# A change to a kernel

A Trainium2 kernel in Tile. Each change is traced through the code before it is run; then its result is given, and at the end why.

## The reference

~~~python
import jax
import jax.numpy as jnp
from jax import lax
import numpy as np
D_MODEL = 1024
BATCH = 1
SEQ = 2048
DEPTH = 1
CHUNK = 64
HEAD_DIM = 64
D_RWKV = 512
D_ATT = 512
D_MIX = D_RWKV + D_ATT
N_RWKV_HEADS = D_RWKV // HEAD_DIM
N_ATT_HEADS = D_ATT // HEAD_DIM
LORA_W = 64
LORA_A = 64
N_LEFT_CHUNKS = 8
BAND = (N_LEFT_CHUNKS + 1) * CHUNK
REL_CLIP = 128
N_REL = CHUNK + REL_CLIP
RMS_EPS = 1e-6
GN_EPS = 64e-5
D_SHIFT = 4 * D_RWKV + LORA_W + LORA_A
D_IN = D_SHIFT + 4 * D_ATT
kernel_name = 'hybrid_rwkv7_chunkattn_adaln_trunk'
def rms_norm(x, g):
    x32 = x.astype(jnp.float32)
    y = x32 * lax.rsqrt(jnp.mean(x32 * x32, axis=-1, keepdims=True) + RMS_EPS)
    return y.astype(x.dtype) * g
def token_shift(p, mu):
    prev = jnp.pad(p, ((0, 0), (1, 0), (0, 0)))[:, :-1]
    return p + mu * (prev - p)
def rwkv7_step(state, inp):
    r_t, w_t, k_t, v_t, a_t, b_t = inp
    sa = jnp.einsum('bhij,bhj->bhi', state, a_t)
    state = state * w_t[:, :, None, :] + sa[..., None] * b_t[:, :, None, :] + v_t[..., None] * k_t[:, :, None, :]
    y = jnp.einsum('bhij,bhj->bhi', state, r_t)
    return state, y
def rwkv7_mix(ps, w0, w2, a0, a2, k_k, k_a, r_k, lnx_g, lnx_b):
    b_, s_, _ = ps.shape
    f32 = jnp.float32
    r, k, v, g, wd, ad = jnp.split(ps, [D_RWKV, 2 * D_RWKV, 3 * D_RWKV, 4 * D_RWKV, 4 * D_RWKV + LORA_W], axis=-1)
    w_log = -jax.nn.softplus(-(w0 + jnp.tanh(wd) @ w2).astype(f32)) - 0.5
    decay = jnp.exp(-jnp.exp(w_log))
    a = jax.nn.sigmoid((a0 + ad @ a2).astype(f32))
    heads = lambda t: t.astype(f32).reshape(b_, s_, N_RWKV_HEADS, HEAD_DIM)
    r, k, v, decay, a = heads(r), heads(k), heads(v), heads(decay), heads(a)
    kk = k * k_k.astype(f32).reshape(N_RWKV_HEADS, HEAD_DIM)
    kk = kk / jnp.maximum(jnp.sqrt(jnp.sum(kk * kk, axis=-1, keepdims=True)), 1e-12)
    k = k * (1.0 + (a - 1.0) * k_a.astype(f32).reshape(N_RWKV_HEADS, HEAD_DIM))
    seq_first = lambda t: jnp.moveaxis(t, 1, 0)
    state0 = jnp.zeros((b_, N_RWKV_HEADS, HEAD_DIM, HEAD_DIM), f32)
    _, y = lax.scan(rwkv7_step, state0, (seq_first(r), seq_first(decay), seq_first(k), seq_first(v), seq_first(-kk), seq_first(kk * a)))
    y = jnp.moveaxis(y, 0, 1)
    mean = jnp.mean(y, axis=-1, keepdims=True)
    yc = y - mean
    y = yc * lax.rsqrt(jnp.mean(yc * yc, axis=-1, keepdims=True) + GN_EPS)
    y = y.reshape(b_, s_, D_RWKV) * lnx_g.astype(f32) + lnx_b.astype(f32)
    bonus = jnp.sum(r * k * r_k.astype(f32), axis=-1, keepdims=True) * v
    y = y + bonus.reshape(b_, s_, D_RWKV)
    return y.astype(ps.dtype), g
def chunk_band_attention(q, k, v, q_g, k_g, rel_bias):
    b_, s_, _ = q.shape
    nc = s_ // CHUNK
    pad = N_LEFT_CHUNKS * CHUNK
    def heads(t):
        return t.reshape(b_, s_, N_ATT_HEADS, HEAD_DIM).transpose(0, 2, 1, 3)
    q = heads(rms_norm(q.reshape(b_, s_, N_ATT_HEADS, HEAD_DIM), q_g).reshape(b_, s_, D_ATT))
    k = heads(rms_norm(k.reshape(b_, s_, N_ATT_HEADS, HEAD_DIM), k_g).reshape(b_, s_, D_ATT))
    v = heads(v)
    qc = q.reshape(b_, N_ATT_HEADS, nc, CHUNK, HEAD_DIM)
    def band(t):
        tp = jnp.pad(t, ((0, 0), (0, 0), (pad, 0), (0, 0))).reshape(b_, N_ATT_HEADS, nc + N_LEFT_CHUNKS, CHUNK, HEAD_DIM)
        return jnp.concatenate([tp[:, :, i:i + nc] for i in range(N_LEFT_CHUNKS + 1)], axis=3)
    kb, vb = band(k), band(v)
    s = jnp.einsum('bhnqd,bhnkd->bhnqk', qc, kb).astype(jnp.float32) * (HEAD_DIM ** -0.5)
    dist = jnp.arange(CHUNK)[:, None] + pad - jnp.arange(BAND)[None, :]
    rel_idx = jnp.clip(dist, -(CHUNK - 1), REL_CLIP) + (CHUNK - 1)
    bias = rel_bias[:, rel_idx].astype(jnp.float32)
    valid = (jnp.arange(nc)[:, None] * CHUNK + jnp.arange(BAND)[None, :] - pad) >= 0
    s = s + bias[None, :, None]
    s = jnp.where(valid[None, None, :, None, :], s, -1e30)
    p = jax.nn.softmax(s, axis=-1).astype(v.dtype)
    o = jnp.einsum('bhnqk,bhnkd->bhnqd', p, vb)
    return o.reshape(b_, N_ATT_HEADS, s_, HEAD_DIM).transpose(0, 2, 1, 3).reshape(b_, s_, D_ATT)
def setup_inputs(seed: int = 0) -> dict:
    key = jax.random.key(seed)
    ks = jax.random.split(key, 22)
    n = lambda i, shape: jax.random.normal(ks[i], shape, jnp.float32)
    L = DEPTH
    return {
        'x': n(0, (BATCH, SEQ, D_MODEL)),
        'c': n(1, (BATCH, D_MODEL)),
        'norm_g': 1.0 + 0.1 * n(2, (L, D_MODEL)),
        'w_ada': n(3, (L, D_MODEL, 3 * D_MODEL)) * (0.5 * D_MODEL ** -0.5),
        'b_ada': 0.02 * n(4, (L, 3 * D_MODEL)),
        'w_in': n(5, (L, D_MODEL, D_IN)) * (D_MODEL ** -0.5),
        'mu_shift': jax.random.uniform(ks[6], (L, D_SHIFT), jnp.float32),
        'w0': -1.0 + 0.5 * n(7, (L, D_RWKV)),
        'w2': n(8, (L, LORA_W, D_RWKV)) * (0.5 * LORA_W ** -0.5),
        'a0': 0.5 * n(9, (L, D_RWKV)),
        'a2': n(10, (L, LORA_A, D_RWKV)) * (0.5 * LORA_A ** -0.5),
        'k_k': 0.85 + 0.05 * n(11, (L, D_RWKV)),
        'k_a': 1.0 + 0.05 * n(12, (L, D_RWKV)),
        'r_k': 0.1 * n(13, (L, N_RWKV_HEADS, HEAD_DIM)),
        'lnx_g': 1.0 + 0.1 * n(14, (L, D_RWKV)),
        'lnx_b': 0.02 * n(15, (L, D_RWKV)),
        'q_norm_g': 1.0 + 0.1 * n(16, (L, HEAD_DIM)),
        'k_norm_g': 1.0 + 0.1 * n(17, (L, HEAD_DIM)),
        'rel_bias': 0.5 * n(18, (L, N_ATT_HEADS, N_REL)),
        'w_out': n(19, (L, D_MIX, D_MODEL)) * (D_MIX ** -0.5),
    }
def reference(x, c, norm_g, w_ada, b_ada, w_in, mu_shift, w0, w2, a0, a2, k_k, k_a, r_k, lnx_g, lnx_b, q_norm_g, k_norm_g, rel_bias, w_out):
    c_act = jax.nn.silu(c)
    for l in range(DEPTH):
        mod = c_act @ w_ada[l] + b_ada[l]
        shift, scale, gate = jnp.split(mod, 3, axis=-1)
        h = rms_norm(x, norm_g[l]) * (1.0 + scale[:, None, :]) + shift[:, None, :]
        proj = h @ w_in[l]
        ps = token_shift(proj[..., :D_SHIFT], mu_shift[l])
        pa = proj[..., D_SHIFT:]
        y_r, g_r = rwkv7_mix(ps, w0[l], w2[l], a0[l], a2[l], k_k[l], k_a[l], r_k[l], lnx_g[l], lnx_b[l])
        q, ka, va, g_a = jnp.split(pa, 4, axis=-1)
        y_a = chunk_band_attention(q, ka, va, q_norm_g[l], k_norm_g[l], rel_bias[l])
        y = jnp.concatenate([y_r * jax.nn.silu(g_r), y_a * jax.nn.silu(g_a)], axis=-1)
        x = x + gate[:, None, :] * (y @ w_out[l])
    return x
_drawn_inputs = setup_inputs
def setup_inputs(seed=0):
    import zlib
    import numpy as np
    out = dict(_drawn_inputs(seed))
    spreads = {}
    factors = {'b_ada': 4.614,
     'w2': 5.488,
     'k_k': 40.344,
     'k_a': 7.012,
     'lnx_g': 5.127,
     'lnx_b': 27.27,
     'q_norm_g': 8.0,
     'k_norm_g': 8.0,
     'rel_bias': 8.0}
    for name, (base, spread) in spreads.items():
        noise = np.random.default_rng([zlib.crc32(name.encode()), seed]).standard_normal(out[name].shape)
        drawn = base * np.exp(spread * noise) if base else spread * noise
        out[name] = jnp.asarray(drawn.astype(out[name].dtype))
    for name, factor in factors.items():
        out[name] = (out[name] * factor).astype(out[name].dtype)
    return out
~~~

## The kernel

This version passes the check below. Parts that the changes do not touch are left out, as marked.

~~~python
import math
from contextlib import ExitStack, nullcontext
import numpy as np
import concourse.bass as bass
import concourse.tile as tile
from concourse import mybir
F32 = mybir.dt.float32
F32R = mybir.dt.float32r
BF16 = mybir.dt.bfloat16
AF = mybir.ActivationFunctionType
ALU = mybir.AluOpType
AX = mybir.AxisListType
PSUM = bass.MemoryType.PSUM
DRAM = bass.MemoryType.DRAM
# ... lines 15 to 20 stand in the diff
NP = 4
TA = 512
TR = 256
NCB = TR // 64
C0 = math.exp(-0.5)
BIG = 1e30
SC = {}
_o = 0
for _n, _w in [("ng", 8), ("bada", 24), ("mu", 17), ("w0", 4), ("a0", 4), ("kk", 4), ("ka", 4),
               ("rk", 4), ("lg", 4), ("lb", 4), ("qg", 1), ("kg", 1), ("rbc", 8), ("c", 8)]:
    SC[_n] = (_o, _o + _w)
    _o += _w
NSC = _o
PN = 3
I0, I1 = 0.02, 0.3
HB = 2
# ... lines 37 to 47 stand in the diff
NCP = CS["ma"][0]
def consts():
    c = np.zeros((P, NCS), np.float32)
    a = lambda n: c[:, CS[n][0]:CS[n][1]]
    a("ident")[:] = np.eye(P)
    s = np.arange(P)[:, None] % 64
    t = np.arange(P)[None, :]
    a("mq")[:] = np.where(t < 64, s <= t, s < t - 64)
# ... lines 56 to 61 stand in the diff
    return c
def body(tc, nc, x, xT, wi, wadaT, wadaG, wo, sc, cst, bx, w2, a2, cb, eyes, outT):
    ctx = ExitStack()
    with ctx:
        pool = lambda name, st=ctx, **k: st.enter_context(tc.tile_pool(name=name, **k))
        cp = pool("cp", bufs=1)
        dp = pool("dp", bufs=1, space=DRAM)
        wx = pool("wx", bufs=2)
        psp = pool("psp", bufs=2, space=PSUM)
        y_d = dp.tile([NP, P, S], F32, name="y_d")
        ar_d = dp.tile([NP, P, 2 * S], F32, name="ar_d")
        kb_d = dp.tile([NP, P, 2 * S], F32, name="kb_d")
        bv_d = dp.tile([NP, P, S], F32, name="bv_d")
        v_d = dp.tile([NP, P, S], F32, name="v_d")
        sg_d = dp.tile([NP, P, S], F32, name="sg_d")
        sct = cp.tile([P, NSC], F32, name="sct")
        nc.sync.dma_start(out=sct, in_=sc)
        cs = cp.tile([P, NCP], F32, name="cs")
        nc.sync.dma_start(out=cs, in_=cst[:, 0:NCP])
        col = lambda n, i: sct[:, SC[n][0] + i:SC[n][0] + i + 1]
        cols = lambda n: sct[:, SC[n][0]:SC[n][1]]
        C = lambda n: cs[:, CS[n][0]:CS[n][1]]
        ident = C("ident")
# ... lines 85 to 90 left out
        nhalf = cp.tile([P, 16], F32, name="nhalf")
        nc.gpsimd.memset(nhalf, -0.5)
        one = cp.tile([P, 1], F32, name="one")
        nc.gpsimd.memset(one, 1.0)
        def sub(eng, out, full, hi):
            eng.tensor_tensor(out=out, in0=full, in1=hi.bitcast(F32), op=ALU.subtract)
        ld1 = [None]
        def split_half(src, q):
            return split(src[:, q * 512:(q + 1) * 512])
        def split(src):
            raw = wx.tile([P, 512], F32, name="raw", tag="raw", bufs=3)
            ld1[0] = nc.sync.dma_start(out=(raw if len(src.shape) == 2 else raw.rearrange("p (a b) -> p a b", b=src.shape[2])), in_=src)
            hi = wx.tile([P, 512], F32R, name="whi", tag="whi", bufs=3)
            nc.scalar.copy(out=hi, in_=raw)
            lo = wx.tile([P, 512], F32R, name="wlo", tag="wlo", bufs=3)
            sub(nc.gpsimd, lo, raw, hi)
            return hi, lo
        def gemm_k(ps, w, h, k, kw, first, last):
            (wh, wl), (hh, hl) = w, h
            f = slice(kw * P, kw * P + P)
            nc.tensor.matmul(ps, lhsT=wh[:, f], rhs=hh[:, k, :], start=first, stop=False)
            nc.tensor.matmul(ps, lhsT=wh[:, f], rhs=hl[:, k, :], start=False, stop=False)
            nc.tensor.matmul(ps, lhsT=wl[:, f], rhs=hh[:, k, :], start=False, stop=last)
        def gemm(ps, src, h):
            ws = [split_half(src, q) for q in range(2)]
            for k in range(KT):
                gemm_k(ps, ws[k // 4], h, k, k % 4, k == 0, k == KT - 1)
        modv = cp.tile([P, 24], F32, name="modv")
        wcall = cp.tile([P, NP, S // 64], F32, name="wcall")
        def mod_part(wp, sil, ms):
            for m in ms:
                w = wp.tile([P, D], F32, name="wada", bufs=7)
                nc.sync.dma_start(out=w, in_=wadaT[m])
                nc.vector.tensor_tensor_reduce(out=w, in0=w, in1=sil, scale=1.0, scalar=0.0, op0=ALU.mult, op1=ALU.add,
# ... lines 125 to 132 stand in the diff
    xa_d = dp.tile([KT, P, S], F32, name="xa_d")
    yr_d = dp.tile([NP, P, S], F32, name="yr_d")
    rq = pool("rq", e["ctx"], bufs=1, side="right", reuse_waits="tile")
    NB = S // TR
    l_d = dp.tile([NB, NCB * 2 * 8, 32, 32], F32, name="l_d")
    xt_d = dp.tile([NB, NCB * 2 * 8, 32, 32], F32, name="xt_d")
    blk_st = {}
    late = [None]
    def home(b, first):
        return late[0] if b % 3 == 2 else first
    def load2(name, src, b):
        o = home(b, ra).tile([P, NP, NCB, 2, 64], F32, name=f"{name}{b % 3}", bufs=1)
        nc.sync.dma_start(out=o.rearrange("p k a b c -> p k (a b c)"),
                          in_=src[:, :, 2 * b * TR:2 * (b + 1) * TR].rearrange("k p t -> p k t"))
        return o
    def diag(b, q, blk):
        o = 64 - 64 * q + 32 * blk
        g = blk_st[b]["g"].rearrange("p c (k q) t -> p q (c k) t", q=2)
        return g[o:o + 32, q, :, 64 + 32 * blk:96 + 32 * blk]
    def dview(d, b, q, blk):
        return d[b].rearrange("(k q h) s t -> k q s h t", k=2, q=2)[blk, q]
    def prefetch(b):
        blk_st[b] = dict(ar=load2("ar", ar_d, b), kb=load2("kb", kb_d, b))
    def qchunk(b, c, psa):
        s_ = blk_st[b]
        ar, kb = s_["ar"], s_["kb"]
        if c == 0:
            s_["g"] = home(b, rq).tile([P, NCB, 8, P], F32, name=f"g{b % 3}", bufs=1)
        g = s_["g"]
        pqs = [psa("ps_q").rearrange("p (a b) -> p a b", b=P) for _ in range(2)]
        with tc.manual_schedule(engines=PE_ONLY):
            for i in range(4):
                for q in range(2):
                    hr = slice(64 * q, 64 * q + 64)
                    nc.tensor.matmul(pqs[q][:, i, :], lhsT=kb[hr, i, c, :, :].rearrange("p a b -> p (a b)"),
                                     rhs=ar[hr, i, c, :, :], start=(i == 0), stop=(i == 3))
        for q in range(2):
            nc.vector.tensor_tensor(out=g[:, c, q::2, :], in0=pqs[q], in1=C("mq").unsqueeze(1).broadcast_to([P, 4, P]), op=ALU.mult)
        if c == NCB - 1:
            for blk in range(2):
                for q in range(2):
                    nc.sync.dma_start(out=dview(l_d, b, q, blk), in_=diag(b, q, blk))
    def qmat(b, psa):
        prefetch(b)
        for c in range(NCB):
            qchunk(b, c, psa)
            yield
    def inv(b):
        lt = rq.tile([P, 32, 32], F32, name="lt", bufs=1)
        xt = rq.tile([P, 16, 32], F32, name="xtt", bufs=1)
        nc.sync.dma_start(out=xt.rearrange("p a b -> p (a b)"), in_=eyes)
# ... lines 184 to 189 stand in the diff
            nc.vector.tensor_tensor(out=pv_, in0=xt[:, 0:nj, s].unsqueeze(2).broadcast_to([P, nj, nt]),
                                    in1=lt[:, s, s + 1:32].unsqueeze(1).broadcast_to([P, nj, nt]), op=ALU.mult)
            nc.vector.tensor_tensor(out=xt[:, 0:nj, s + 1:32], in0=xt[:, 0:nj, s + 1:32], in1=pv_, op=ALU.add)
            yield
        for q in range(2):
            nc.sync.dma_start(out=xt_d[b, :, q::2, :], in_=xt[64 * q:64 * q + 64])
# ... lines 196 to 225 stand in the diff
def run(*items):
    N = 60
    done = [0] * len(items)
    for i in range(1, N + 1):
        for j, (g, n, f0, f1) in enumerate(items):
            want = int(n * min(1.0, max(0.0, (i / N - f0) / (f1 - f0))) + 1e-6)
            while done[j] < want:
                next(g, None)
                done[j] += 1
def drain(g):
    for _ in g:
        pass
def phase_a(tc, nc, e):
    x, xT, wi, bx, cst, cb, wadaG, w2, a2 = (e[k] for k in ("x", "xT", "wi", "bx", "cst", "cb", "wadaG", "w2", "a2"))
    C, col, cols, ident, derived = (e[k] for k in ("C", "col", "cols", "ident", "derived"))
    g1, modv, wcall, nhalf, psp, wx, pool, one = (e[k] for k in ("g1", "modv", "wcall", "nhalf", "psp", "wx", "pool", "one"))
    y_d, ar_d, kb_d, bv_d, v_d, sg_d = (e[k] for k in ("y_d", "ar_d", "kb_d", "bv_d", "v_d", "sg_d"))
    gemm, gemm_k, split, mod_part, sub, ld1 = (e[k] for k in ("gemm", "gemm_k", "split", "mod_part", "sub", "ld1"))
    st = ExitStack()
    with st:
        ap = pool("ap", st, bufs=1)
        ps_t = pool("ps_t", st, bufs=3, space=PSUM)
# ... lines 248 to 256 left out
        def TT(o, i0, i1, eng=nc.vector):
            eng.tensor_tensor(out=o, in0=i0, in1=i1, op=ALU.mult)
        def TS(eng, o, i, a, b):
            eng.tensor_scalar(out=o, in0=i, scalar1=a, scalar2=b, op0=ALU.mult, op1=ALU.add)
# ... lines 261 to 266 left out
        def load_x(b):
            ss = ap.tile([P, 8], F32, name="ss", bufs=2)
            for i in range(8):
                xt = ap.tile([P, 512], F32, name="xt", tag="xt", bufs=2)
# ... lines 271 to 275 left out
        def load_x0():
# ... lines 277 to 286 left out
            ps = pst("ps_ss")
# ... lines 288 to 338 left out
        first = [psp.tile([P, 512], F32, name=f"ps_first{i}", tag="pj") for i in range(2)] + [pst("ps_first2"), pst("ps_first3")]
# ... lines 340 to 371 left out
        for src in (w2, a2):
# ... lines 373 to 376 left out
            hi, lo = (ap.tile([P, 512], F32R, name=f"lw{len(lws)}{i}") for i in range(2))
# ... lines 378 to 383 left out
        bones = ap.tile([P, P], F32R, name="bonesr")
# ... lines 385 to 391 left out
        ma, mb = mab[:, 0:384], mab[:, 384:640]
# ... lines 393 to 397 left out
                nc.tensor.matmul(sm[o, j:j + 2], lhsT=sq[:, i * 64:(i + 1) * 64], rhs=C("bo2"), start=True, stop=True)
# ... lines 399 to 401 left out
        def proj(b, p, h, hold):
# ... lines 403 to 409 left out
            def gm(j):
                if b + p == 0:
                    return first[j]
                ps = psp.tile([P, 512], F32, name="ps_qkvg", tag="pj")
                gemm(ps, wi[17 + 4 * j + p], h)
                return ps
            for j in range(2):
                ps = gm(j)
# ... lines 418 to 426 left out
            ps = gm(2)
# ... lines 428 to 430 left out
            rq = ap.tile([P, 16], F32, name="rq", bufs=2)
# ... lines 432 to 475 left out
        def attn(b, p, hold):
# ... lines 477 to 488 left out
            for u in range(2):
# ... lines 490 to 493 left out
                for hh_ in range(2):
                    for v in range(2):
# ... lines 496 to 516 left out
                        for lo in range(0, nk, 3):
                            hi = min(nk, lo + 3)
# ... lines 519 to 538 left out
                for h2 in range(2):
                    hr = slice(64 * h2, 64 * h2 + 64)
# ... lines 541 to 547 left out
        def shift(b, ft, h, out):
            ps = psp.tile([P, 512], F32, name="ps_r", tag="pj")
# ... lines 550 to 558 left out
        def rproj(b, p, h):
            tsl = slice(b * TA, b * TA + TA)
            tsl2 = slice(2 * b * TA, 2 * b * TA + 2 * TA)
            if p == 0:
                lo = W("lora")
# ... lines 564 to 566 left out
                for q in range(2):
                    hr = slice(64 * q, 64 * q + 64)
                    hi = lor[0][q][0:64]
# ... lines 570 to 597 left out
            nc.vector.tensor_tensor_scan(sig, C("scan"), sig, 0.0, ALU.mult, ALU.add)
# ... lines 599 to 622 left out
            for q in range(2):
                hr = slice(64 * q, 64 * q + 64)
# ... lines 625 to 635 left out
            pb = psm("ps_b")
            for i in range(2):
                nc.tensor.matmul(pb, lhsT=bones, rhs=rks[i], start=(i == 0), stop=(i == 1))
            bv = r1
# ... lines 640 to 645 left out
        def gate():
# ... lines 647 to 650 left out
            for hf in range(2):
                acc = W("gacc")
                for k in range(KT):
                    w = wx.tile([P, 512], F32, name="raw", tag="raw", bufs=3)
# ... lines 655 to 659 left out
                    if k % 2 == 1:
                        yield
                ps = pst("ps_gate")
                for m in range(4):
                    nc.tensor.matmul(ps[:, m:m + 1], lhsT=acc[:, m * P:(m + 1) * P], rhs=one, start=True, stop=True)
                o = 16 + 4 * hf
                nc.vector.tensor_tensor(out=modv[:, o:o + 4], in0=ps[:, 0:4], in1=cols("bada")[:, o:o + 4], op=ALU.add)
                yield
        nblk = S // TA
        std = [(f"p{p} r{p}", "-1" if p == 0 else str(p - 1)) for p in range(NP)]
        prev = None
        for b in range(nblk):
            h = h0 if b == 0 else build_h(b, rb_next)
            holds = [[] for _ in range(NP)]
            jobs = {f"p{p}": (proj(b, p, h, holds[p]), 4) for p in range(NP)}
            jobs.update({f"r{p}": (rproj(b, p, h), 9) for p in range(NP)})
            att = {str(p): attn(b, p, holds[p]) for p in range(NP)}
            att["-1"] = prev
            for u, (gj, aj) in enumerate(std if b + 1 < nblk else LAST):
                if b + 1 == nblk and aj == "3":
                    kst.close()
                    ra = pool("ra", e["ctx"], bufs=1, side="right", reuse_waits="tile")
                if u == 1 and b + 1 < nblk:
                    with (tc.issue_after(ld1[0].ins) if b == 0 else nullcontext()):
                        rb_next = load_x(b + 1)
                gj = [jobs[n] for n in gj.split()]
                aj = [att[n] for n in aj.split() if att[n] is not None]
                g, a = seq(*(t[0] for t in gj)), seq(*aj)
                gt = gate() if (b, u) == GU else iter(())
                run((g, sum(t[1] for t in gj) + EX, 0, 1), (a, 8 * len(aj), F0, F1), (gt, 10, G0, G1))
                drain(gt)
                drain(a)
                drain(g)
            prev = att[str(NP - 1)]
            if b + 1 < nblk:
                for _ in range(NPRE):
                    next(prev)
        late = [jobs[n] for n in LATE.split()]
        ast.close()
# ... lines 699 to 713 stand in the diff
    st = ExitStack()
    with st:
        rp = pool("rp", st, bufs=1, reuse_waits="tile")
        q_["late"][0] = rp
        ps_m = pool("ps_mr", st, bufs=2, space=PSUM, reuse_waits="tile")
# ... lines 719 to 729 stand in the diff
            b, c = divmod(n, NCB)
            s_ = blk_st[b]
            return s_["ar"][:, :, c], s_["kb"][:, :, c], s_["g"][:, c]
        def state_keys(n):
            kb = of(n)[1]
            pk = psm("ps_kt")
            for p in range(NP):
                nc.tensor.transpose(pk[:, p * P:(p + 1) * P], kb[:, p].rearrange("p a b -> p (a b)"), ident)
# ... lines 738 to 765 stand in the diff
                a = 64 - 64 * q
                nc.scalar.copy(out=t1s[n][a + 32:a + 64], in_=pms[q][a + 32:a + 64])
        def merge2(n):
            g = of(n)[2]
            pms = [psm(f"ps_mh{q}")[:, 0:128].rearrange("p (a b) -> p a b", b=32) for q in range(2)]
            for i in range(4):
                for q in range(2):
                    a = 64 - 64 * q
                    nc.tensor.matmul(pms[q][a:a + 32, i, :], lhsT=t1s[n][a + 32:a + 64, i, :], rhs=g[a + 32:a + 64, 2 * i + q, 96:128],
                                     start=(i == 0), stop=(i == 3))
            for q in range(2):
                a = 64 - 64 * q
                nc.scalar.copy(out=g[a:a + 32, q::2, 96:128], in_=pms[q][a:a + 32])
        def from_values(n):
            g = of(n)[2]
            pys[n] = [ps_y.tile([P, NP, 64], F32, name=f"ps_py{q}", tag=f"y{q}") for q in range(2)]
            for i in range(NP):
                for q, (hr, ho) in enumerate(HALVES):
# ... lines 784 to 795 stand in the diff
            pus = [ps_u.tile([P, NP, 64], F32, name=f"ps_u{q}", tag="u") for q in range(2)]
# ... lines 797 to 813 stand in the diff
            yr = slice(64 * (n % 2), 64 * (n % 2) + 64)
            for i in range(NP):
                for q, (hr, _) in enumerate(HALVES):
                    nc.tensor.matmul(pys[n][q][hr, i, :], lhsT=ar[hr, i, 0, :], rhs=z[hr, i, :], start=(i == 0), stop=False)
            for i in range(NP):
                for q, (hr, _) in enumerate(HALVES):
                    nc.tensor.matmul(pys[n][q][hr, i, :], lhsT=g[:, 2 * i + q, 0:64], rhs=uvs[n][:, 2 * i + q, :],
# ... lines 821 to 943 stand in the diff
    fm = lambda v: v.reshape(-1, P).T
    x = f["x"][0]
    wt = lambda w: w.reshape(KT, P, -1, P).transpose(2, 1, 0, 3).reshape(-1, P, D)
    rb = f["rel_bias"][0]
    dup = lambda v: np.concatenate([v, v])[:, None]
    parts = {
        "ng": fm(f["norm_g"][0]), "bada": fm(f["b_ada"][0]), "mu": fm(f["mu_shift"][0]), "w0": fm(f["w0"][0]),
        "a0": fm(f["a0"][0]), "kk": fm(f["k_k"][0]), "ka": fm(f["k_a"][0]), "rk": fm(f["r_k"][0].reshape(-1)),
        "lg": fm(f["lnx_g"][0]), "lb": fm(f["lnx_b"][0]), "qg": dup(f["q_norm_g"][0]), "kg": dup(f["k_norm_g"][0]),
        "c": fm(f["c"][0]), "rbc": np.broadcast_to(rb[:, 191], (P, 8)),
    }
    dist = 128 + np.arange(P)[:, None] - np.arange(256)[None, :]
    idx = np.clip(dist, -63, 128) + 63
    return {
        "x": x.reshape(16, P, D), "xT": x.T.reshape(KT, P, S), "wi": wt(f["w_in"][0]), "wadaT": f["w_ada"][0].T.reshape(24, P, D)[:16], "wadaG": f["w_ada"][0][:, 2 * D:].reshape(KT, P, D),
        "wo": wt(f["w_out"][0]), "sc": np.concatenate([parts[n] for n in SC], axis=1), "cst": consts(),
        "cb": np.broadcast_to(f["c"][0], (P, D)), "bx": rb[:, idx].transpose(1, 0, 2), "w2": f["w2"][0], "a2": f["a2"][0],
        "eyes": np.repeat(np.eye(32, dtype=np.float32).reshape(16, 2, 32).transpose(1, 0, 2).reshape(2, 512), 64, axis=0),
    }
def kernel(**inputs):
    import concourse.bacc as bacc
    from concourse.bass_utils import run_bass_kernel_spmd as run
    nc = bacc.Bacc("TRN2", target_bir_lowering=False, num_devices=1)
    arrays, args = {}, {}
    for n, v in layout(inputs).items():
        v = np.ascontiguousarray(v)
        arrays["in_" + n] = v
        args[n] = nc.dram_tensor("in_" + n, v.shape, mybir.dt.from_np(v.dtype), kind="ExternalInput").ap()
    args["outT"] = nc.dram_tensor("out_0", _OUT, F32, kind="ExternalOutput").ap()
    with tile.TileContext(nc, **TCARGS) as tc:
        body(tc, nc, **args)
    r = run(nc, [arrays], core_ids=[0])
    o = np.asarray(r.results[0]["out_0"])
    return np.ascontiguousarray(o.reshape(D, S).T).reshape(1, S, D)
~~~

## The check

Each version is built for the chip and then run in the instruction-level simulator with its race detector on. The run must end, and the outputs must be finite and agree with the reference within bounds. A version can fail by a data race, a semaphore race, a deadlock, NaN or inf, wrong values, a read of memory that it has not written, or a refusal by the build. The simulator fills memory that was never written with NaN and refuses most reads of bytes that still belong to an earlier tile. Tile gives a tile its slot at its first write; tiles of one tag take their slots in the order in which the code first writes them, while other ready work may be reordered; a deadlock over slots is found when the kernel is built.

## Change 1, to the kernel above

~~~diff
--- before.py
+++ after.py
@@ -15,6 +15,7 @@
 P = 128
 TCARGS = dict(schedule_with_timeline_sim=True)
 PE_ONLY = {mybir.EngineType.PE}
+PINNED = {mybir.EngineType.PE, mybir.EngineType.DVE, mybir.EngineType.Activation}
 S = 2048
 D = 1024
 KT = D // P
@@ -37,11 +38,10 @@
 EX = 0
 LAST, LATE = [("p0 r0", "-1"), ("p1 r1", "0"), ("p2", "1"), ("p3 r2", "2"), ("", "3")], "r3"
 G0, G1, GU, A0 = 0, 1, (1, 3), 0
-N0, FS = 26, [24] * 7 + [60]
 F0, F1, NPRE = 0.01, 0.97, 1
 CS = {}
 _o = 0
-for _n, _w in [("ident", 128), ("mq", 128), ("bo2", 2), ("scan", TA), ("ma", 384), ("mb", 256), ("bones", 128)]:
+for _n, _w in [("ident", 128), ("mq", 128), ("bo2", 2), ("scan", TA), ("ma", 384), ("mb", 256), ("bones", 128), ("cen", 128)]:
     CS[_n] = (_o, _o + _w)
     _o += _w
 NCS = _o
@@ -56,6 +56,7 @@
     blk = (np.arange(P)[:, None] // 64 == np.arange(P)[None, :] // 64)
     a("bones")[:] = blk
     a("bo2")[:] = blk[:, ::64]
+    a("cen")[:] = np.eye(P) - blk / 64.0
     a("ma")[64:, 0:64] = BIG
     a("mb")[:64, 192:] = BIG
     a("scan")[:] = (np.arange(TA) % 64 != 0)
@@ -125,8 +126,8 @@
                                                accum_out=modv[:, m:m + 1])
                 nc.vector.tensor_tensor(out=modv[:, m:m + 1], in0=modv[:, m:m + 1], in1=col("bada", m), op=ALU.add)
         g1 = derived(8)
-        q, att0 = phase_a(tc, nc, locals())
-        phase_r(tc, nc, locals(), q, att0)
+        q = phase_a(tc, nc, locals())
+        phase_r(tc, nc, locals(), q)
 def q_setup(tc, nc, e, ra):
     eyes, pool, dp, C, ar_d, kb_d, y_d = (e[k] for k in ("eyes", "pool", "dp", "C", "ar_d", "kb_d", "y_d"))
     wo, xT, outT, psp, modv, split_half, gemm_k, sub = (e[k] for k in ("wo", "xT", "outT", "psp", "modv", "split_half", "gemm_k", "sub"))
@@ -184,6 +185,7 @@
         for q in range(2):
             nc.sync.dma_start(out=lt[64 * q:64 * q + 64], in_=l_d[b])
         pd = rq.tile([P, 512], F32, name="pd", bufs=1)
+        yield
         for s in range(31):
             nj, nt = s // 2 + 1, 31 - s
             pv_ = pd[:, 0:nj * nt].rearrange("p (a b) -> p a b", b=nt)
@@ -196,30 +198,29 @@
         for blk in range(2):
             for q in range(2):
                 nc.sync.dma_start(out=diag(b, q, blk), in_=dview(xt_d, b, q, blk))
-    def output(b, half, t0=0, n=512):
-        tsl = slice(b * 512 + t0, b * 512 + t0 + n)
-        src, dst, y = (xT, xa_d, y_d) if half else (xa_d, outT, yr_d)
+    def output(b, half):
+        tsl = slice(b * 512, b * 512 + 512)
         yh, yl = [], []
         for k in range(4):
-            r = rq.tile([P, 512], F32, name="yraw", bufs=2)[:, 0:n]
-            nc.sync.dma_start(out=r, in_=y[k, :, tsl])
-            yh.append(ra.tile([P, 512], F32R, name=f"yh{k}", bufs=1)[:, 0:n])
+            r = rq.tile([P, 512], F32, name="yraw", bufs=4)
+            nc.sync.dma_start(out=r, in_=y_d[k, :, tsl])
+            yh.append(ra.tile([P, 512], F32R, name=f"yh{k}", bufs=1))
             nc.scalar.copy(out=yh[k], in_=r)
-            yl.append(ra.tile([P, 512], F32R, name=f"yl{k}", bufs=1)[:, 0:n])
+            yl.append(ra.tile([P, 512], F32R, name=f"yl{k}", bufs=1))
             sub(nc.gpsimd, yl[k], r, yh[k])
         for m in range(KT):
             w = split_half(wo[m], half)
-            xt = rq.tile([P, 512], F32, name="xres", bufs=3)[:, 0:n]
-            nc.sync.dma_start(out=xt, in_=src[m, :, tsl])
-            ps = psp.tile([P, 512], F32, name="ps_out", tag="pj")[:, 0:n]
+            xt = rq.tile([P, 512], F32, name="xres", bufs=3)
+            nc.sync.dma_start(out=xt, in_=xT[m, :, tsl])
+            ps = psp.tile([P, 512], F32, name="ps_out", tag="pj")
             for k in range(4):
                 gemm_k(ps, w, (yh[k].unsqueeze(1), yl[k].unsqueeze(1)), 0, k, k == 0, k == 3)
                 if k < 3:
                     yield
             nc.vector.scalar_tensor_tensor(out=xt, in0=ps, scalar=modv[:, 16 + m:17 + m], in1=xt, op0=ALU.mult, op1=ALU.add)
-            nc.gpsimd.dma_start(out=dst[m, :, tsl], in_=xt)
-            yield
-    return dict(xa_d=xa_d, yr_d=yr_d, ra=ra, prefetch=prefetch, st=blk_st, qchunk=qchunk, qmat=qmat, inv=inv, output=output, late=late)
+            nc.gpsimd.dma_start(out=xa_d[m, :, tsl], in_=xt)
+            yield
+    return dict(xa_d=xa_d, yr_d=yr_d, y_d=y_d, rq=rq, ra=ra, prefetch=prefetch, st=blk_st, qchunk=qchunk, qmat=qmat, inv=inv, output=output, late=late)
 def seq(*gs):
     for g in gs:
         yield from g
@@ -699,15 +700,16 @@
         q = q_setup(tc, nc, e, ra)
         att0 = q["output"](0, 1)
         gs = seq(*(t[0] for t in late)), seq(q["qmat"](0, pst), q["inv"](0), q["qmat"](1, pst))
-        run((gs[0], 9 * len(late), 0, 1), (gs[1], 40, 0, 1), (att0, N0, A0, 1))
+        run((gs[0], 9 * len(late), 0, 1), (gs[1], 41, 0, 1), (att0, 32, A0, 1))
         for g in gs:
             drain(g)
-        return q, att0
-def phase_r(tc, nc, e, q_, att0):
+        drain(att0)
+        return q
+def phase_r(tc, nc, e, q_):
     C, col, ident = (e[k] for k in ("C", "col", "ident"))
-    nhalf, pool, wcall = (e[k] for k in ("nhalf", "pool", "wcall"))
-    bv_d, v_d, sg_d, wo, outT, wx, psp, modv = (e[k] for k in ("bv_d", "v_d", "sg_d", "wo", "outT", "wx", "psp", "modv"))
-    xa_d, yr_d, ra, blk_st, output = (q_[k] for k in ("xa_d", "yr_d", "ra", "st", "output"))
+    nhalf, pool, wcall, sub, gemm_k = (e[k] for k in ("nhalf", "pool", "wcall", "sub", "gemm_k"))
+    bv_d, v_d, sg_d, wo, xT, cst, outT, wx, psp, modv = (e[k] for k in ("bv_d", "v_d", "sg_d", "wo", "xT", "cst", "outT", "wx", "psp", "modv"))
+    xa_d, yr_d, y_d, rq, ra, blk_st = (q_[k] for k in ("xa_d", "yr_d", "y_d", "rq", "ra", "st"))
     NB, NCH = S // TR, S // 64
     LO, HI = slice(0, 64), slice(64, 128)
     HALVES = ((LO, HI), (HI, LO))
@@ -719,11 +721,10 @@
         ps_y = pool("ps_y", st, bufs=1, space=PSUM, reuse_waits="tile")
         ps_u = pool("ps_u", st, bufs=2, space=PSUM, reuse_waits="tile")
         psm = lambda name: ps_m.tile([P, 512], F32, name=name, tag="m")
-        pinned = lambda: tc.manual_schedule(engines=PE_ONLY)
         bc = lambda t: t.unsqueeze(2).broadcast_to([P, 8, 64])
-        kts, uvs, x1s, t1s, pys, pairs, last = {}, {}, {}, {}, {}, {}, []
+        kts, uvs, x1s, t1s, pys, vfs, sides, fins = {}, {}, {}, {}, {}, {}, {}, []
         def load_pair(name, src, m):
-            o = rp.tile([P, NP, P], F32, name=name, bufs=2)
+            o = rp.tile([P, NP, P], F32, name=name, bufs=1)
             nc.sync.dma_start(out=o, in_=src[:, :, m * P:(m + 1) * P].rearrange("k p t -> p k t"))
             return o
         def of(n):
@@ -738,28 +739,30 @@
             kts[n] = rp.tile([P, 8, 64], F32, name="kt", bufs=2)
             nc.scalar.copy(out=kts[n].rearrange("p a b -> p (a b)"), in_=pk)
         def values(n):
-            vf = pairs[n // 2][0]
+            vf = vfs.pop(n // 2)
             pv = psm("ps_vr")
             for p in range(NP):
-                nc.tensor.transpose(pv[:, p * P:(p + 1) * P], vf[:, p], ident)
+                nc.tensor.matmul(pv[:, p * P:(p + 1) * P], lhsT=vf[:, p], rhs=cen, start=(p == 0), stop=(p == NP - 1))
             pv = pv.rearrange("p (a b) -> p a b", b=64)
             for d in range(2):
-                uvs[n + d] = rp.tile([P, 8, 64], F32, name="uv", bufs=4)
+                uvs[n + d] = rp.tile([P, 8, 64], F32, name="uv", bufs=3)
                 for q, (hr, _) in enumerate(HALVES):
                     nc.scalar.copy(out=uvs[n + d][hr, q::2, :], in_=pv[64 * d:64 * d + 64, q::2, :])
-        def turn(n):
-            g = of(n)[2]
-            x1s[n] = rp.tile([P, 4, 32], F32, name="x1", bufs=1)
-            for q in range(2):
+        def turn(b):
+            g = blk_st[b]["g"]
+            x1s[b] = rp.tile([P, NCB, 4, 32], F32, name="x1", bufs=1)
+            for c in range(NCB):
+              for q in range(2):
                 a = 64 - 64 * q
-                nc.vector.transpose(out=x1s[n][a:a + 32], in_=g[a:a + 32, q::2, 64:96])
+                nc.vector.transpose(out=x1s[b][a:a + 32, c], in_=g[a:a + 32, c, q::2, 64:96])
         def merge1(n):
             g = of(n)[2]
+            x1 = x1s[n // NCB][:, n % NCB]
             pms = [psm(f"ps_mg{q}")[:, 0:128].rearrange("p (a b) -> p a b", b=32) for q in range(2)]
             for i in range(4):
                 for q in range(2):
                     a = 64 - 64 * q
-                    nc.tensor.matmul(pms[q][a + 32:a + 64, i, :], lhsT=g[a:a + 32, 2 * i + q, 96:128], rhs=x1s[n][a:a + 32, i, :],
+                    nc.tensor.matmul(pms[q][a + 32:a + 64, i, :], lhsT=g[a:a + 32, 2 * i + q, 96:128], rhs=x1[a:a + 32, i, :],
                                      start=(i == 0), stop=(i == 3))
             t1s[n] = rp.tile([P, 4, 32], F32, name="mg", bufs=1)
             for q in range(2):
@@ -784,12 +787,12 @@
                     nc.tensor.matmul(pys[n][q][ho, i, :], lhsT=g[hr, 2 * i + q, 64:128], rhs=uvs[n][hr, 2 * i + q, :], start=(i == 0), stop=False)
         def from_state(n, z):
             ar = of(n)[0]
-            pb = rp.tile([P, 4, 64], F32, name="pb", bufs=2)
+            pb = rp.tile([P, 4, 64], F32, name="pb", bufs=1)
             for i in range(NP):
                 for q, (hr, ho) in enumerate(HALVES):
                     nc.tensor.matmul(pys[n][q][ho, i, :], lhsT=ar[hr, i, 1, :], rhs=z[hr, i, :], start=False, stop=(i == 3))
-            nc.scalar.copy(out=pb[HI], in_=pys[n][0][HI])
-            nc.vector.tensor_copy(out=pb[LO], in_=pys[n][1][LO])
+            for q, (hr, ho) in enumerate(HALVES):
+                nc.scalar.copy(out=pb[ho], in_=pys[n][q][ho])
             return pb
         def solve(n, pb):
             g = of(n)[2]
@@ -797,17 +800,16 @@
             for i in range(NP):
                 for q, (hr, ho) in enumerate(HALVES):
                     nc.tensor.matmul(pus[q][ho, i, :], lhsT=g[ho, 2 * i + q, 64:128], rhs=pb[ho, i, :], start=(i == 0), stop=(i == 3))
-            nc.scalar.copy(out=uvs[n][HI, 0::2, :], in_=pus[0][HI])
-            nc.vector.tensor_copy(out=uvs[n][LO, 1::2, :], in_=pus[1][LO])
+            for q, (hr, ho) in enumerate(HALVES):
+                nc.scalar.copy(out=uvs[n][ho, q::2, :], in_=pus[q][ho])
         def state(n, z):
             pz = ps_u.tile([P, NP, 64], F32, name="ps_z", tag="u")
             for i in range(NP):
                 for q, (hr, _) in enumerate(HALVES):
                     nc.tensor.matmul(pz[hr, i, :], lhsT=kts[n][:, 2 * i + q, :], rhs=uvs[n][:, 2 * i + q, :], start=(i == 0), stop=(i == 3))
-            za = rp.tile([P, NP, 64], F32, name="za", bufs=1)
-            nc.vector.tensor_tensor(out=za, in0=pz, in1=z, op=ALU.add)
             zn = rp.tile([P, NP, 64], F32, name="z", tag="z", bufs=2)
-            nc.vector.tensor_tensor(out=zn, in0=za, in1=wcall[:, :, n].unsqueeze(2).broadcast_to([P, NP, 64]), op=ALU.mult)
+            nc.vector.tensor_tensor(out=zn, in0=pz, in1=z, op=ALU.add)
+            nc.vector.tensor_tensor(out=zn, in0=zn, in1=wcall[:, :, n].unsqueeze(2).broadcast_to([P, NP, 64]), op=ALU.mult)
             return zn
         def read_out(n, z, ys):
             ar, _, g = of(n)
@@ -821,123 +823,184 @@
                                      start=False, stop=(i == 3))
             for q, (hr, _) in enumerate(HALVES):
                 nc.scalar.copy(out=ys[yr, q::2, :], in_=pys[n][q][hr])
-        def gn1(ys):
-            s1 = rp.tile([P, 8], F32, name="s1", bufs=2)
-            nc.vector.tensor_reduce(out=s1, in_=ys, axis=AX.X, op=ALU.add)
-            nc.vector.tensor_scalar(out=s1, in0=s1, scalar1=-1.0 / 64, scalar2=None, op0=ALU.mult)
-            nc.gpsimd.tensor_tensor(out=ys, in0=ys, in1=bc(s1), op=ALU.add)
+        def square(ys):
             ysq = rp.tile([P, 8, 64], F32, name="ysq", bufs=1)
             nc.scalar.activation(ysq, ys, AF.Square)
+            return ysq
+        def spread(ysq):
             s2 = rp.tile([P, 8], F32, name="s2", bufs=2)
             nc.vector.tensor_reduce(out=s2, in_=ysq, axis=AX.X, op=ALU.add)
             nc.vector.tensor_scalar(out=s2, in0=s2, scalar1=1.0 / 64, scalar2=64e-5, op0=ALU.mult, op1=ALU.add)
             rs = rp.tile([P, 8], F32, name="rsg", bufs=2)
             nc.gpsimd.tensor_tensor(out=rs, in0=s2, in1=nhalf[:, 0:8], op=ALU.pow)
             return rs
-        def gn2(m, ys, rs):
-            _, gg, bv = pairs.pop(m)
+        def scaled(ys, rs):
             nc.vector.tensor_tensor(out=ys, in0=ys, in1=bc(rs), op=ALU.mult)
+        def flip(ys):
             pf = psm("ps_yf")
             for p in range(NP):
                 nc.tensor.transpose(pf[:, p * P:(p + 1) * P], ys[:, 2 * p:2 * p + 2, :].rearrange("p a b -> p (a b)"), ident)
             yf = rp.tile([P, NP, P], F32, name="yf", bufs=2)
             for p in range(NP):
                 nc.scalar.activation(yf[:, p, :], pf[:, p * P:(p + 1) * P], AF.Identity, scale=col("lg", p), bias=col("lb", p))
+            return yf
+        def gated(m, yf):
+            gg, bv = sides.pop(m)
             nc.vector.tensor_tensor(out=yf, in0=yf, in1=bv, op=ALU.add)
             nc.vector.scalar_tensor_tensor(out=yf, in0=yf, scalar=0.5, in1=gg, op0=ALU.mult, op1=ALU.mult)
-            if m >= NCH // 2 - 2:
-                last.append(yf)
+            j = m - (NCH // 2 - 2)
+            if j < 0:
+                nc.sync.dma_start(out=yr_d[:, :, m * P:(m + 1) * P].rearrange("k p t -> p k t"), in_=yf)
+                return
+            if j == 0:
+                fins.extend(rp.tile([P, NP, 2, P], F32R, name=f"fin{i}", tag=t, bufs=1) for i, t in enumerate(("ar2", "kb2")))
+            nc.scalar.copy(out=fins[0][:, :, j, :], in_=yf)
+            sub(nc.vector, fins[1][:, :, j, :], yf, fins[0][:, :, j, :])
+        def load_sides(m):
+            sides[m] = load_pair("gg", sg_d, m), load_pair("bv", bv_d, m)
+        wres = {}
+        def load_w(m, half):
+            raw = wx.tile([P, 512], F32, name="raw", tag="raw", bufs=3)
+            nc.sync.dma_start(out=raw, in_=wo[m, :, half * 512:half * 512 + 512])
+            if m < 3:
+                hi, lo = (wx.tile([P, 512], F32R, name=t, tag=t, bufs=3) for t in ("whi", "wlo"))
             else:
-                nc.sync.dma_start(out=yr_d[:, :, m * P:(m + 1) * P].rearrange("k p t -> p k t"), in_=yf)
-        def out_last(j):
-            tsl = slice(S - 256 + j * P, S - 128 + j * P)
-            xt = rp.tile([P, KT, P], F32, name="xlast", bufs=1)
-            nc.sync.dma_start(out=xt, in_=xa_d[:, :, tsl].rearrange("m p t -> p m t"))
-            for hf in range(2):
-                ps = psp.tile([P, 4, P], F32, name="ps_last", tag="pj")
-                for i in range(4):
-                    m = 4 * hf + i
-                    w = wx.tile([P, 512], F32, name="raw", tag="raw", bufs=3)
-                    nc.sync.dma_start(out=w, in_=wo[m, :, 0:512])
+                hi, lo = (rp.tile([P, 512], F32R, name=f"{t}{m}", bufs=1) for t in ("wrh", "wrl"))
+            nc.scalar.copy(out=hi, in_=raw)
+            sub(nc.vector, lo, raw, hi)
+            wres[m] = hi, lo
+        def fetch_y(job, k):
+            b, half, t0, n = job
+            r = rq.tile([P, 512], F32, name="yraw", bufs=4)[:, 0:n]
+            nc.sync.dma_start(out=r, in_=(y_d if half else yr_d)[k, :, b * 512 + t0:b * 512 + t0 + n])
+            return r
+        def split_y(r, k):
+            n = r.shape[1]
+            hi, lo = (ra.tile([P, 512], F32R, name=f"{t}{k}", bufs=1)[:, 0:n] for t in ("yh", "yl"))
+            nc.scalar.copy(out=hi, in_=r)
+            sub(nc.gpsimd, lo, r, hi)
+            return hi.unsqueeze(1), lo.unsqueeze(1)
+        def outputs(jobs, fin):
+            ys = None
+            late = None
+            for ji, job in enumerate(jobs):
+                b, half, t0, n = job
+                tsl = slice(b * 512 + t0, b * 512 + t0 + n)
+                src, dst = (xT, xa_d) if half else (xa_d, outT)
+                nxt = jobs[ji + 1] if ji + 1 < len(jobs) else None
+                if fin:
+                    ys = [tuple(f[:, k].rearrange("p a b -> p (a b)").unsqueeze(1) for f in fins) for k in range(4)]
+                elif ys is None:
+                    ys = [split_y(fetch_y(job, k), k) for k in range(4)]
+                ny, raws = [], []
+                for m in range(KT):
+                    xt = rq.tile([P, 512], F32, name="xres", bufs=3)[:, 0:n]
+                    nc.sync.dma_start(out=xt, in_=src[m, :, tsl])
+                    ps = psp.tile([P, 512], F32, name="ps_out", tag="pj")[:, 0:n]
+                    if m == 4 and nxt:
+                        raws = [fetch_y(nxt, k) for k in range(4)]
                     for k in range(4):
-                        nc.tensor.matmul(ps[:, i, :], lhsT=w[:, k * P:(k + 1) * P], rhs=last[j][:, k, :], start=(i + k == 0), stop=(i + k == 6))
-                    yield
-                for i in range(4):
-                    m = 4 * hf + i
-                    nc.vector.scalar_tensor_tensor(out=xt[:, m, :], in0=ps[:, i, :], scalar=modv[:, 16 + m:17 + m], in1=xt[:, m, :],
-                                                   op0=ALU.mult, op1=ALU.add)
-                nc.gpsimd.dma_start(out=outT[4 * hf:4 * hf + 4, :, tsl].rearrange("m p t -> p m t"), in_=xt[:, 4 * hf:4 * hf + 4, :])
-        fill = seq(att0, *(output(b, half) for b, half in ((1, 1), (2, 1), (0, 0), (3, 1), (1, 0), (2, 0))), output(3, 0, 0, 256))
+                        gemm_k(ps, wres[m], ys[k], 0, k, k == 0, k == 3)
+                        if m == KT - 1 and nxt:
+                            ny.append(split_y(raws[k], k))
+                        if k == 3 and half and nxt and nxt[1] == 0:
+                            load_w(m, 0)
+                        if k == 0 and late:
+                            late()
+                            late = None
+                        if k == 3:
+                            def late(xt=xt, ps=ps, m=m, dst=dst, tsl=tsl):
+                                nc.vector.scalar_tensor_tensor(out=xt, in0=ps, scalar=modv[:, 16 + m:17 + m], in1=xt, op0=ALU.mult, op1=ALU.add)
+                                nc.gpsimd.dma_start(out=dst[m, :, tsl], in_=xt)
+                        yield
+                ys = ny
+                if not nxt:
+                    late()
+                    late = None
+        jobs = [(b, 1, 0, 512) for b in (1, 2, 3)] + [(b, 0, 0, 512) for b in (0, 1, 2)] + [(3, 0, 0, 256)]
+        fill = outputs(jobs, False)
         work = dict(inv=iter(()), calls=0, done=0)
-        def gap(n=1):
-            for _ in range(n):
-                next(fill, None)
+        def gap():
+            next(fill, None)
             work["calls"] += 1
-            want = min(32, max(0, 32 * (work["calls"] - 4) // 14))
+            want = min(32, max(0, 2 * (work["calls"] - 4)))
             while work["done"] < want:
                 next(work["inv"], None)
                 work["done"] += 1
-        def begin(n):
-            state_keys(n)
-            turn(n)
-        with pinned():
+        cen = rp.tile([P, P], F32, name="cen", bufs=1)
+        nc.sync.dma_start(out=cen, in_=cst[:, CS["cen"][0]:CS["cen"][1]])
+        with tc.manual_schedule(engines=PINNED):
+            for m in range(KT):
+                load_w(m, 1)
             z = rp.tile([P, NP, 64], F32, name="z", tag="z", bufs=2)
             nc.gpsimd.memset(z, 0.0)
-            pairs[0] = [load_pair("vf", v_d, 0)]
+            vfs[0] = load_pair("vf", v_d, 0)
+            load_sides(0)
+            turn(0)
+            state_keys(0)
             values(0)
-            begin(0)
             merge1(0)
             gap()
             merge2(0)
             gap()
             from_values(0)
-            pend = ys = None
+            pend = None
             for n in range(NCH):
                 b, c = divmod(n, NCB)
+                even, more = n % 2 == 0, n + 1 < NCH
                 if c == 0:
                     if b + 2 < NB:
                         q_["prefetch"](b + 2)
                     work.update(inv=q_["inv"](b + 1) if b + 1 < NB else iter(()), calls=0, done=0)
-                more = n + 1 < NCH
+                    next(work["inv"], None)
                 pb = from_state(n, z)
                 gap()
                 if more:
-                    begin(n + 1)
+                    state_keys(n + 1)
+                solve(n, pb)
+                if even and more:
+                    vfs[n // 2 + 1] = load_pair("vf", v_d, n // 2 + 1) if n + 2 < NCH else None
+                if even and pend is not None:
+                    scaled(*pend[1:])
                 gap()
-                solve(n, pb)
+                gap()
+                yf = None
+                if even and pend is not None:
+                    yf = flip(pend[1])
+                elif not even and more:
+                    values(n + 1)
+                zn = state(n, z)
+                if even:
+                    ys = rp.tile([P, 8, 64], F32, name="ys", bufs=1)
+                read_out(n, z, ys)
+                z = zn
+                if not even:
+                    ysq = square(ys)
+                gap()
+                if yf is not None:
+                    gated(pend[0], yf)
+                    load_sides(n // 2)
                 gap()
                 if more:
+                    if c == NCB - 1:
+                        turn(b + 1)
                     merge1(n + 1)
-                if n % 2 == 0:
-                    pairs[n // 2] += [load_pair("gg", sg_d, n // 2), load_pair("bv", bv_d, n // 2)]
-                elif more:
-                    pairs[(n + 1) // 2] = [load_pair("vf", v_d, (n + 1) // 2)]
-                gap()
-                if n % 2 == 0 and pend is not None:
-                    gn2(*pend)
-                elif n % 2 == 1 and more:
-                    values(n + 1)
-                zn = state(n, z)
-                if n % 2 == 0:
-                    ys = rp.tile([P, 8, 64], F32, name="ys", bufs=2)
-                read_out(n, z, ys)
-                z = zn
                 gap()
                 if more:
                     merge2(n + 1)
-                if n % 2 == 1:
-                    pend = (n // 2, ys, gn1(ys))
-                gap()
+                if not even:
+                    pend = n // 2, ys, spread(ysq)
                 if b + 2 < NB:
                     q_["qchunk"](b + 2, c, psm)
                 if more:
                     from_values(n + 1)
-            for _ in range(20):
+            for _ in range(12):
                 next(fill, None)
-            gn2(*pend)
+            scaled(*pend[1:])
+            yf = flip(pend[1])
             drain(fill)
-            drain(out_last(0))
-            drain(out_last(1))
+            gated(pend[0], yf)
+            drain(outputs([(3, 0, 256, 256)], True))
 _OUT = (KT, P, S)
 def layout(a):
     f = {k: np.ascontiguousarray(np.asarray(v)) for k, v in a.items()}
~~~

### Trace

1. The diff, hunk by hunk.
   - `PINNED` names PE, DVE and Activation. `N0, FS` go.
   - `CS` gains "cen", 128 columns at the end, filled with `np.eye(P) - blk / 64.0`.
   - `phase_a` returns only `q` and drains `att0`.
   - `inv` gains one `yield` before its loop.
   - `output` loses its half-0 form. Its `yraw` goes from 2 to 4 bufs in `rq`.
   - `phase_r` takes `y_d`, `rq`, `xT`, `cst`, `sub` and `gemm_k`.
   - `load_pair` drops to bufs=1, `uv` to 3, `pb` to 1, `ys` to 1. `za` is gone. `x1` covers a whole block.
   - `values` becomes a matmul with `cen`, and `gn1`'s mean subtraction is removed.
   - `gn1`/`gn2` split into `square`, `spread`, `scaled`, `flip`, `gated`.
   - `outputs` with resident weights `wres` replaces `output`/`out_last`. The final two token groups go to `fins` on tags `ar2`, `kb2`.
   - `gap` and the main loop are reordered, all inside `manual_schedule(engines=PINNED)`.

2. Names and the "cen" constant. `NCP = CS["ma"][0]` is unchanged, because "cen" comes last. `cst` is a parameter of `body`, so it is in `locals()`; `y_d` and `rq` are locals of `q_setup`. `cen` is filled by DMA before `values(0)`. Each resolves.

3. Does centring v replace the mean subtraction? y is linear in v row by row, and the recurrence over i has equal coefficients, so the head-mean of y is y of the head-mean of v. The decay, k, a and b terms act on j only. The bonus still reads `bv_d`. The four matmuls use `start=(p == 0)` over disjoint columns of one bank. The Trainium skill (PSUM page) states that `first_mm` clears the bits of the whole bank on the quadrants written, and later matmuls then overwrite where the bit is clear. This closes.

4. `inv` counts. Direct `next` at c == 0, then 32 more: 1 + 31 loop yields + the closing part = 33 calls. `want` reaches 32 at calls = 20. With six gaps per n, `turn(b + 1)` at c = 3 follows call 23. The inverse blocks are therefore traced before `turn` reads them.

5. Single-slot tiles under pinned order. `vf`: loaded at even n for n//2+1, read by `values(n + 1)` at odd n; n = 30 stores None, which is never popped. `gg`/`bv`: `gated` pops, then `load_sides(n // 2)`. `uv` with 3: at n = 1 uv2 takes the third slot and uv3 takes uv0's, last read at n = 0; at n = 3, uv4 and uv5 take those of uv1 and uv2, last read at n = 1 and n = 2. `ys`: `flip` at n = 2 precedes `read_out(2)`. `x1`: `merge1` of the previous block is earlier in PE order. No cycle.

6. Output PSUM and weights. `ps_out` has 2 slots on "pj": ps of m+1 is begun, then `late()` reads ps of m, before m+2 begins. `load_w(m, 0)` is traced after the k = 3 matmuls of m in job (3,1), so the reload into `wrh{m}` or the whi rotation waits for those reads. `fins` share tags with `ar2`/`kb2`, last used by block 5 (n ≤ 23), and are first written at n = 30. Closed.

7. Space in `phase_r`. cp about 4192 B printed, wx 9×2048 = 18432, rq 32768+4096+2048+2048+8192+6144 = 55296, ra 32768+16384 = 49152. For rp: ar2/kb2 16384, g2 16384, vf/gg/bv 6144, kt 4096, uv 6144, x1 2048, mg 512, pb 1024, z 2048, ys 2048, ysq 2048, s2/rsg 128, yf 4096, wrh/wrl 20480, cen 512 = 84096. The sum is 211168, against about 212992 (224 − 16 KiB in the Trainium skill's SBUF page). About 1,700 B remain for lines 85 to 90, which are left out, so the printed part fits.

8. Order of the `yr_d` traffic. Question: does every `fetch_y` with half 0 come after the stores it reads? The writer is `gated`: `nc.sync.dma_start(out=yr_d[:, :, m * P:(m + 1) * P]...)`, run at even n with `pend[0]` = n//2 − 1. The reader is `if m == 4 and nxt: raws = [fetch_y(nxt, k) for k in range(4)]`.
   - Each job yields 4×8 = 32 times, so the fetch for job j falls in step 32(j−1)+17.
   - Each `gap` takes one step. Two gaps precede the loop, then six per n: n holds calls 3+6n to 8+6n.

9. The jobs are (1,1), (2,1), (3,1), (0,0), (1,0), (2,0), (3,0).
   - j = 3, job (0,0): step 81, first gap of n = 13. It needs groups 0–3; `gated(3)` is at n = 8. Fine.
   - j = 4, job (1,0): step 113, third gap of n = 18. It needs groups 4–7; `gated(7)` is at n = 16. Fine.
   - j = 5, job (2,0): step 145. n = 23 holds calls 141–146, so this is its fifth gap. It needs columns 1024–1535, groups 8–11. `gated(10)` ran at n = 22. `pend` becomes group 11 only at the end of n = 23, and `gated(11)` runs at n = 24 after call 150.
   - j = 6, job (3,0): step 177, first gap of n = 29. It needs groups 12–13; `gated(13)` is at n = 28. Fine.

10. Does anything close j = 5? The four DMAs read `yr_d[k, :, 1024:1536]` in program order before any write of columns 1408–1535. Tile takes dependences from code order, so the later store is ordered after the read, never before it. `yr_d` is a fresh DRAM tile with bufs=1, and no other line writes it. So 128 columns are read while never written, on every schedule. The bytes are NaN; if the read itself is let through, they pass through `split_y`, the matmuls and `late` into `outT` for tokens 1408–1535.

11. Weighing. The centring, slots, weights and `inv` counts hold, and space is tight but fits in the printed lines. The early fetch of job (2,0) is certain and does not depend on timing. The forecast is a read of never-written DRAM in `yr_d`, with NaN as its visible consequence if the read itself is let through.

Verdict before the run: it reads memory that it has not written, or goes out of bounds (chance of passing: 6 in 100).

### Result

The version produced NaN or inf.

~~~text
NonfiniteError: yr_d_11926 has 16384 nan elements, 25%
~~~

## Trying a fix

Steps 8 to 10 found it: job (2,0) fetches at m == 4, call 145, before gated(11). One fetch_y reads 128 × 512 = 65536 elements; the missing 128 columns are 128 × 128 = 16384, the 25% of yr_d_11926. The fetch must start at call 151 or later; m == 5 gives 149, m == 6 gives 153.

~~~diff
--- before.py
+++ after.py
@@ -898,5 +898,5 @@
                     nc.sync.dma_start(out=xt, in_=src[m, :, tsl])
                     ps = psp.tile([P, 512], F32, name="ps_out", tag="pj")[:, 0:n]
-                    if m == 4 and nxt:
+                    if m == 6 and nxt:
                         raws = [fetch_y(nxt, k) for k in range(4)]
                     for k in range(4):
~~~

The fetches move to calls 89, 121, 153 and 185, that is n = 14, 19, 25 and 30. Group 11 is stored at n = 24, and the other jobs gain room. The raws are still traced before m == 7 splits them, and no slot or space total changes. The remaining risk is a fault after n = 23 that the NaN hid: the reloaded weights, fins on shared tags, the tail or the centring's rounding. Chance of passing: 85 in 100.

The patched version passed the check.

The run confirms that moving the fetch ends the NaN and that the later code passes the check; the patched version was not run on a chip. The patch cures the fault: group 11 is stored before the fetch for job (2,0) is traced. It shortens the prefetch lead by eight steps for all the jobs, including those that had room. A condition on that one job would have kept the rest at m == 4.

## Why change 1 failed

Tile takes the dependences between conflicting accesses from the order in which the code lists them, so a store listed later cannot feed an earlier read. A repair therefore has to change the order in the code.

On a chip (not run) the same program order would read whatever DRAM held there, so tokens 1408 to 1535 would be wrong. The kernel before the change lacked this prefetch: `output` loaded its `y` when its own job began.

The trace in hindsight. The cause was reached before the run. Steps 8 to 10 decided it, and their counts hold. The error names `yr_d`, so the NaN was flagged at that array; step 10's path onward into `outT` was not shown, and the run ended in a report of NaN in the data, not in the refusal of an unwritten read that the verdict named; step 11 had allowed for that. The patched version keeps the `cen` centring, the single slots and the weight reload, so the doubts closed in steps 3, 5 and 6 stay closed. Step 7's fit left lines 85 to 90 open; the version got past the build.

To carry over. When a rewritten filler generator prefetches a later job's input from a DRAM tile that the main loop is still filling, convert the prefetch point into a call number and compare it, job by job, with the call after which the last needed column group is stored.
